# A change to a kernel

A Trainium2 kernel in raw Bass. Each change is traced through the code before it is run; then its result is given, and at the end why.

## The inputs

From the reference program:

~~~python
D_MODEL = 1024
BATCH = 1
SEQ = 1024
DEPTH = 1
CTX_LEN = 256
GRID_W = 64
N_MOD = 6
EPS = 1e-6
GLA_HEADS = 4
GLA_DK = 64
GLA_DV = 128
GLA_LR = 16
GLA_TAU = 16.0
GLA_CHUNK = 64
ML_HEADS = 4
ML_DH = 128
ML_CHUNK = 64
CONV_K = 3
N_GROUPS = 4
EXP_PER_GROUP = 8
N_EXPERTS = N_GROUPS * EXP_PER_GROUP
TOP_K = 2
D_EXPERT = 512
MOE_BLOCK = 128
GLA_QK_W = GLA_HEADS * GLA_DK
GLA_V_W = GLA_HEADS * GLA_DV
ML_W = ML_HEADS * ML_DH
MIX_W = GLA_V_W + ML_W
IN_SPLITS = (GLA_QK_W, GLA_QK_W, GLA_V_W, GLA_V_W, 2 * GLA_LR, 2 * ML_W, ML_W, ML_W, 2 * ML_HEADS, 2 * ML_HEADS)
IN_W = sum(IN_SPLITS)
MIX_WIDTH = 512
N_BRANCH = 4
MLA_HEADS = 8
QK_NOPE = 64
QK_ROPE = 32
V_HEAD = 64
Q_LORA = 384
KV_LORA = 256
ROPE_THETA = 10000.0
Q_BLOCK = 128
POOL_WINDOWS = (2, 4, 8, 16)
POOL_GROUP = MIX_WIDTH // 4
SSD_HEADS = 8
SSD_HEADDIM = 64
SSD_GROUPS = 2
SSD_STATE = 64
SSD_CHUNK = 128
CONV_WIDTH = 4
SSD_XBC = SSD_HEADS * SSD_HEADDIM + 2 * SSD_GROUPS * SSD_STATE
LRU_BLOCKS = 8
def setup_inputs(seed=0):
    out = dict(first_inputs(seed))
    for name, value in second_inputs(seed + 1).items():
        if name != "x":
            out[name + "_2"] = value
    return out
def setup_inputs(seed=0):
    import zlib
    import numpy as np
    out = dict(_drawn_inputs(seed))
    spreads = {}
    factors = {'ml_conv_b': 8.0,
     'ml_i_b': 8.0,
     'ml_norm_g': 3.014,
     'router_group_b': 3.49,
     'router_expert_b': 4.253,
     'q_norm_2': 8.0,
     'kv_norm_2': 8.0,
     'ssd_conv_b_2': 48.168,
     'ssd_d_2': 39.336,
     'lru_conv_b_2': 12.986,
     'lru_b_a_2': 200.0,
     'lru_b_i_2': 64.0,
     'g_ple_2': 200.0,
     'pool_scale_2': 5.961,
     'ssd_dt_bias_2': 64.0,
     'ssd_a_log_2': 8.0,
     'ssd_norm_2': 8.0,
     'lru_w_a_2': 2.925,
     'g_mlp_2': 3.628}
    for name, (base, spread) in spreads.items():
        noise = np.random.default_rng([zlib.crc32(name.encode()), seed]).standard_normal(out[name].shape)
        drawn = base * np.exp(spread * noise) if base else spread * noise
        out[name] = __import__('jax').numpy.asarray(drawn.astype(out[name].dtype))
    for name, factor in factors.items():
        out[name] = (out[name] * factor).astype(out[name].dtype)
    return out
~~~

## The kernel

This version passes the check below. Parts that the changes do not touch are left out, as marked.

~~~python
import math
from contextlib import ExitStack
import numpy as np
import concourse.bass as bass
from concourse import mybir
F32 = mybir.dt.float32
I32 = mybir.dt.int32
F32R = mybir.dt.float32r
U32 = mybir.dt.uint32
ALU = mybir.AluOpType
ACT = mybir.ActivationFunctionType
AX = mybir.AxisListType
P = 128
D = 1024
KD = D // P
SEQ, CTX = 1024, 256
# ... lines 17 to 27 left out
class Stage:
# ... lines 29 to 32 left out
    def __exit__(self, *a):
        if self.used and a[0] is None:
# ... lines 35 to 53 left out
def chunks_of(total, step=BANK):
    return [(a, min(step, total - a)) for a in range(0, total, step)]
# ... lines 56 to 101 left out
class Head:
    NT, SLABS, RING = 2 * KD, 4, 3
    PIECES = [(0, BANK), (BANK, BANK), (2 * BANK, CTX)]
    def __init__(self, nc, s, q, A, C, hh, hl, banks):
# ... lines 106 to 114 left out
        (self.c_in, self.silu, self.used, self.squared, self.gathered, self.summed, self.meant, self.rooted, self.inverted, self.scaled, self.own, self.made,
         self.high) = (s.sem("h_" + n) for n in (
             "c_in", "silu", "used", "squared", "gathered", "summed", "meant", "rooted", "inverted", "scaled", "own", "made", "high"))
        self.moved, self.turned = s.sem("h_moved"), s.sem("h_turned")
# ... lines 119 to 132 left out
    def scalar(self, act):
        S = self.nc.scalar
# ... lines 135 to 146 left out
        for n in range(self.SLABS):
            act.wait_ge(self.used, 2 * n + 2)
            S.activation(self.rows[:, n * BANK:(n + 1) * BANK], self.slab[n][0:2, :], ACT.Copy).then_inc(self.moved, 1)
        for i, (a, m) in enumerate(self.PIECES):
            for k in range(KD):
                n = i * KD + k
                act.wait_ge(self.made, n + 1)
                S.activation(self.h[0][:, k, a:a + m], self.y[n % 4][:, 0:m], ACT.Copy).then_inc(self.high, 1)
    def tensor(self, pe):
# ... lines 156 to 167 left out
        for n in range(self.NT):
            if n % 4 == 0:
                pe.wait_ge(self.moved, n // 4 + 1)
            mm = self.nc.tensor.transpose(self.pm[:, 2 * n:2 * n + 2], self.rows[:, n * P:(n + 1) * P], self.C["ident"][0:2, 0:2])
        mm.then_inc(self.turned, 1)
    def vector(self, dve):
# ... lines 174 to 203 left out
        for i, (a, m) in enumerate(self.PIECES):
            for k in range(KD):
# ... lines 206 to 212 left out
                V.tensor_scalar(y[:, BANK - m if i == 0 else 0:BANK if i == 0 else m], self.x[:, k, a:a + m], gain[:, 1, k:k + 1], shift[:, 0, k:k + 1], ALU.mult, ALU.add).then_inc(self.made, 1)
# ... lines 214 to 228 left out
class Inputs:
    def __init__(self, nc, s, A, R, hh, hl, banks):
# ... lines 231 to 236 left out
        self.filled, self.begun, self.taken, self.rounded, self.turned, self.placed = (
            s.sem("z_" + n) for n in ("filled", "begun", "taken", "rounded", "turned", "placed"))
        self.w_in, self.split, self.used, self.stored = s.sems("w_in", 2), s.sems("split", 2), s.sems("used", 2), s.sems("z_stored", 3)
        self.made = self.moved = 0
        self.first = len(self.pieces) - sum(map(sum, MEMORY_FILLS))
        self.bank = [i % 3 if i < self.first else i % 2 for i in range(len(self.pieces))]
# ... lines 243 to 269 left out
    def multiply(self, pe, count=1):
        for i in range(self.made, min(self.made + count, len(self.pieces))):
            n, a, m, last = self.pieces[i]
            j = n % 2
            pe.wait_ge(self.split[j], n // 2 + 1)
            earlier = [x for x in range(i) if self.bank[x] == self.bank[i]]
            if earlier:
                pe.wait_ge(self.taken, earlier[-1] + 1)
            if n == 0:
                self.head.ready(pe, i)
            out = self.banks[self.bank[i]][:, 0:m]
            for k in range(KD):
                part = slice(k * P, (k + 1) * P)
                mm = product3(self.nc, out, (self.high[j][:, part], self.low[j][:, part]), (self.h[0][:, k, a:a + m], self.h[1][:, k, a:a + m]), k == 0, k == KD - 1)
            mm.then_inc(self.used[j] if last else self.begun, 1)
            self.made += 1
    def rest(self, i):
        return self.A["ada_w"][Head.SLABS + i // 4][:, i % 4 * D:(i % 4 + 1) * D]
    def modulate(self, dve, count):
        for i in range(self.quarters, min(self.quarters + count, N_REST)):
# ... lines 290 to 301 left out
    def reduce(self, pe, out, count):
        for s in range(self.sums, min(self.sums + count, N_REST // 4)):
# ... lines 304 to 312 left out
    def arrived(self, eng, i):
# ... lines 314 to 316 left out
        else:
            eng.wait_ge(self.begun, sum(not p[3] for p in self.pieces[:i + 1]))
    def take(self, act, count, to=None):
        S = self.nc.scalar
        for i in range(self.moved, min(self.moved + count, len(self.pieces))):
            n, a, m, last = self.pieces[i]
            src = self.banks[self.bank[i]][:, 0:m]
            self.arrived(act, i)
            if i in self.slot:
                use = [x for x in self.slot if self.slot[x] == self.slot[i] and x < i]
                if use and max(use) in self.rows:
                    act.wait_ge(self.turned, self.rows.index(max(use)) + 1)
                if use and max(use) in self.out:
                    act.wait_ge(self.stored[self.slot[i]], 16 * sum(x in self.out for x in use))
                S.activation(self.ob[self.slot[i]][:, 0:m], src, ACT.Copy).then_inc(self.taken, 1)
            else:
                dst = to(n, a, m)
                for x, (d, lo, hi) in enumerate(dst):
                    ins = S.activation(d, src[:, lo:hi] if len(d.shape) == 2 else src[:, lo:hi].rearrange("p (r c) -> p r c", c=GRID_W), ACT.Copy)
                ins.then_inc(self.taken, 1)
            self.moved += 1
# ... lines 338 to 360 left out
class Embedding:
    UNITS = 2 * KD
    def __init__(self, nc, s, A, R, Z, hs, mem):
        self.nc, self.A, self.R, self.Z, self.mem, self.raw = nc, A, R, Z, mem, mem.emb_raw
        self.high, self.low = ([hs[:, x, k, 0:D] for k in range(4)] for x in range(2))
        self.arrived, self.rounded, self.split, self.made, self.taken = (s.sem("e_" + n) for n in ("arrived", "rounded", "split", "made", "taken"))
        self.stored = s.sems("e_stored", 3)
        self.multiplied = self.moved = 0
    def gpsimd(self, pool):
        A, g = self.A, self.nc.gpsimd
        parts = [A["pT"][:, 0, :], A["pT"][:, 1, :], *(A["w_ple"][4 * x:4 * x + 4, :, D:D + 2 * P].rearrange("n p c -> p n c") for x in range(2))]
        pool.wait_ge(self.mem.start, 2)
        for i, part in enumerate(parts):
# ... lines 374 to 376 left out
            pool.dma_start(raw if i < 2 else raw.rearrange("p (n c) -> p n c", n=4), part).then_inc(self.arrived, 16)
# ... lines 378 to 383 left out
    def multiply(self, pe, count):
        for m in range(self.multiplied, min(self.multiplied + count, self.UNITS)):
            n, c = divmod(m, 2)
            if m == 0:
                pe.wait_ge(self.split, 4)
                pe.wait_ge(self.Z.taken, len(self.Z.pieces))
            if m >= 2:
                pe.wait_ge(self.taken, m - 1)
            cut = slice(c * BANK, (c + 1) * BANK)
            for k in range(2):
                w = slice((n % 4 * 2 + k) * P, (n % 4 * 2 + k + 1) * P)
                x = 2 + n // 4
                mm = product3(self.nc, self.Z.banks[m % 2][:], (self.high[x][:, w], self.low[x][:, w]), (self.high[k][:, cut], self.low[k][:, cut]), k == 0, k == 1)
            mm.then_inc(self.made, 1)
            self.multiplied += 1
    def take(self, act, count):
        for m in range(self.moved, min(self.moved + count, self.UNITS)):
            n, c = divmod(m, 2)
            j = m % 3
            if m < 3:
                act.wait_ge(self.Z.stored[j], 16 * sum(self.Z.slot[i] == j for i in self.Z.out))
            else:
                act.wait_ge(self.stored[j], 16 * (m // 3))
            act.wait_ge(self.made, m + 1)
            self.nc.scalar.activation(self.Z.ob[j][:], self.Z.banks[m % 2][:], ACT.Copy).then_inc(self.taken, 1)
            act.wait_ge(self.taken, m + 1)
            act.dma_start(self.R["pw"][n][:, c * BANK:(c + 1) * BANK], self.Z.ob[j][:]).then_inc(self.stored[j], 16)
            self.moved += 1
# ... lines 412 to 464 left out
class Linear:
# ... lines 466 to 544 left out
        S, u = self.nc.scalar, self.u
# ... lines 546 to 550 left out
        S, g, u, f = self.nc.scalar, self.g, self.u, self.f
# ... lines 552 to 570 left out
    def step_tensor(self, pe, n, fills):
# ... lines 572 to 587 left out
        self.Z.multiply(pe, fills[0])
# ... lines 589 to 603 left out
        self.Z.multiply(pe, fills[1])
# ... lines 605 to 649 left out
class Memory:
    W = ML_D + 1
    def __init__(self, nc, s, q, A, R, Z, banks, C, earlier):
        self.nc, self.A, self.R, self.Z, self.C, self.earlier = nc, A, R, Z, C, earlier
# ... lines 654 to 658 left out
        with Stage(nc, q.name + "a") as t:
            self.ig, self.fg, self.t, self.unit = (t.sb(n, [64, TOT]) for n in ("ig", "fg", "t", "unit"))
# ... lines 661 to 683 left out
    def gates_vector(self, dve):
        V, st = self.nc.vector, Steps(dve, self.own)
        ig, fg, t, unit = self.ig, self.fg, self.t, self.unit
# ... lines 687 to 690 left out
        st.then(V.memset(unit[:], 1.0))
# ... lines 692 to 699 left out
        for d in range(2):
            for r, c, first in seg[d]:
                st.then(V.tensor_tensor_scan(out=t[r, c], data0=unit[r, c], data1=fg[r, c],
                                             initial=0.0 if first is None else t[r, 0:1], op0=ALU.mult, op1=ALU.add))
# ... lines 704 to 706 left out
        for d in range(2):
            for r, c, first in seg[d]:
                st.then(V.tensor_tensor_scan(out=fg[r, c], data0=ig[r, c], data1=ig[r, c],
                                             initial=0.0 if first is None else fg[r, 0:1], op0=ALU.max, op1=ALU.max))
# ... lines 711 to 718 left out
        S = self.nc.scalar
# ... lines 720 to 725 left out
        S = self.nc.scalar
# ... lines 727 to 743 left out
    def tensor(self, pe, fills):
# ... lines 745 to 750 left out
        for n in range(NCH):
# ... lines 752 to 766 left out
            Z.multiply(pe, fills[n][0])
            self.emb.multiply(pe, EMBED_FILLS[n][0])
# ... lines 769 to 773 left out
            Z.multiply(pe, fills[n][1])
            self.emb.multiply(pe, EMBED_FILLS[n][1])
# ... lines 776 to 789 left out
            Z.multiply(pe, fills[n][2])
            self.emb.multiply(pe, EMBED_FILLS[n][2])
    def scalar(self, act, fills):
        S, Z = self.nc.scalar, self.Z
        for n in range(NCH):
# ... lines 795 to 801 left out
            Z.take(act, fills[n][0] + fills[n][1])
            self.emb.take(act, EMBED_FILLS[n][0] + EMBED_FILLS[n][1])
            if i > 0:
                self.store(act, n - 1)
            Z.take(act, fills[n][2])
            self.emb.take(act, EMBED_FILLS[n][2])
# ... lines 808 to 816 left out
        both = lambda x: x[:, 0:2 * W].rearrange("p (d t) -> p d t", t=W)
# ... lines 818 to 886 left out
def first_scans(nc, A, R, mod, C):
    with Stage(nc, "zs") as s:
# ... lines 889 to 902 left out
        with nc.Block() as block:
# ... lines 904 to 940 left out
            def _(pe):
                head.tensor(pe)
                Z.multiply(pe, 4)
                for n in range(3):
                    lin.gates_tensor(pe, n)
                    Z.multiply(pe, 3)
                for x in range(12):
                    if x == 2:
                        lin.gates_tensor(pe, 3)
                    Z.multiply(pe, 1)
# ... lines 951 to 956 left out
                for x in range(12):
                    Z.multiply(pe, 1)
# ... lines 959 to 965 left out
                Z.multiply(pe, len(Z.pieces))
# ... lines 967 to 969 left out
            def _(act):
                head.scalar(act)
                Z.take(act, 4, lin.place)
                for n in range(2):
                    Z.take(act, 3, lin.place)
                    lin.gates_first(act, n)
                    lin.gates_second(act, n)
                Z.take(act, 3, lin.place)
                for x in range(12):
# ... lines 979 to 985 left out
                    Z.take(act, 1)
# ... lines 987 to 990 left out
                for n in range(NCH):
                    lin.kt_scalar(act, n)
                    Z.take(act, LINEAR_FILLS[n][0], lin.place)
# ... lines 994 to 996 left out
                    Z.take(act, LINEAR_FILLS[n][1], lin.place)
                lin.over(act)
                for x in range(12):
                    Z.take(act, 1)
# ... lines 1001 to 1007 left out
                Z.take(act, len(Z.pieces))
# ... lines 1009 to 1023 left out
class Bridge:
# ... lines 1025 to 1042 left out
        self.hot, self.both, self.cum = s.sb("hot", [P, NCX, 2, NE]), s.sb("both", [P, NCX, NE]), s.sb("cum", [P, NCX, NE])
# ... lines 1044 to 1179 left out
    def tensor(self, pe):
# ... lines 1181 to 1189 left out
        def unit(u):
            pe.wait_ge(self.split, u + 1)
            if u % KD == 0:
                pe.wait_ge(self.left, 4 * (u // KD) + 4)
            if u == 1:
                pe.wait_ge(self.bias_read, 1)
            if u >= self.NB:
                pe.wait_ge(self.x1_done, u - self.NB + 1)
            cut, j = self.half(u // KD), u % self.NW
            for k in range(KD):
                at = slice(k * P, (k + 1) * P)
                mm = product3(self.nc, self.banks[u % self.NB][:], (self.wh[j][:, at], self.wl[j][:, at]), (self.mixh[:, k, cut], self.mixl[:, k, cut]), k == 0, k == KD - 1)
            mm.then_inc(self.used, 1)
# ... lines 1203 to 1215 left out
        def total(c):
# ... lines 1217 to 1237 left out
        def count():
# ... lines 1239 to 1260 left out
        unit(0)
        for u in range(1, 8):
            if u <= 4:
                turn(u + 3)
            unit(u)
            logit(u - 1)
        unit(8)
        spread()
        logit(7)
        unit(9)
        total(0)
        logit(8)
        unit(10)
        logit(9)
        turn_logits(0)
        for u in range(11, 15):
            unit(u)
            logit(u - 1)
            rows(u - 11)
        unit(15)
        logit(14)
        logit(15)
        total(1)
# ... lines 1284 to 1288 left out
        count()
# ... lines 1290 to 1292 left out
        S = self.nc.scalar
# ... lines 1294 to 1662 left out
def experts(nc, A, R, C, B):
    U = 4 * D
    with Stage(nc, "ex") as s:
# ... lines 1666 to 1672 left out
        px, py, pg, pu, pt = s.ps("px", [P, 2 * BANK]), s.ps("py", [P, 2 * BANK]), s.ps("pg"), s.ps("pu"), s.ps("pt")
# ... lines 1674 to 1679 left out
        with nc.Block() as block:
            def count(eng):
                return eng.value_load(pairs[0:1, 0:1], min_val=NE // 2, max_val=NBLK // 2)
            @block.sync
            def _(sp):
                def unit(m, slot, e, part):
                    if not isinstance(m, int) or m >= 3:
                        sp.wait_ge(left, m * 2 - 4)
                    sp.dma_start(raw[slot][:], A["expert_w"][e * 3 + part]).then_inc(raw_in[slot], 16)
                first = sp.value_load(owner[0:1, 1:2], min_val=0, max_val=NE - 1)
                unit(2, 2, first, 0)
                unit(3, 0, 0, 2)
                n = count(sp)
                with sp.Fori(0, n) as i:
                    for j in range(2):
# ... lines 1695 to 1697 left out
                        unit(b * 3 + 4, 1, after, 1)
                        unit(b * 3 + 5, 2, later, 0)
                        unit(b * 3 + 6, 0, after, 2)
            @block.gpsimd
            def _(pool):
# ... lines 1703 to 1715 left out
                n = count(pool)
# ... lines 1717 to 1725 left out
            def _(pe):
# ... lines 1727 to 1731 left out
                def up(u, out, start, j, halves=(0, 1)):
                    for x_ in halves:
# ... lines 1734 to 1746 left out
                n = count(pe)
# ... lines 1748 to 1769 left out
            def _(act):
# ... lines 1771 to 1791 left out
                n = count(act)
# ... lines 1793 to 1818 left out
            def _(dve):
# ... lines 1820 to 1831 left out
                n = count(dve)
# ... lines 1833 to 1890 left out
class Join:
# ... lines 1892 to 2023 left out
        S = self.nc.scalar
# ... lines 2025 to 2052 left out
        weigh(7)
        for t in range(5, NCX):
            square(t)
        root(1)
        for k in range(KD):
            round_(1, k)
    def tensor(self, pe, unit):
        T, C = self.nc.tensor, self.C
        def turn(t):
            pe.wait_ge(self.mixed, t + 1)
            if t >= 2:
                pe.wait_ge(self.added, KD * (t - 1))
            for k in range(KD):
                mm = T.transpose(self.pt[t % 2][k // 4][:, k % 4 * P:(k % 4 + 1) * P], self.y[t % 2][:, k * P:(k + 1) * P], C["ident"][:])
            mm.then_inc(self.turned, 1)
        def sums(t):
            pe.wait_ge(self.squared, t + 1)
            if t == 4:
                pe.wait_ge(self.meant, 1)
            if t == 0:
                pe.wait_ge(self.own, 3)
            for k in range(KD):
                mm = T.matmul(self.ps[:, 2 * t:2 * t + 2], self.sq[t % 2][:, k * P:(k + 1) * P], self.w2[:, k, :], start=k == 0, stop=k == KD - 1)
            mm.then_inc(self.summed, 1)
        def spread(out, c, x):
            for t in range(4 * c, 4 * c + 4):
                T.matmul(out[:, t % 4 * P:(t % 4 + 1) * P], self.v2[:, t, x:x + 1].broadcast_to([P, P]), C["ident"][:], start=True, stop=True).then_inc(self.spread, 1)
        turn(0)
        turn(1)
        for t in range(2, 4):
            sums(t - 2)
            turn(t)
        sums(2)
        sums(3)
        turn(4)
        pe.wait_ge(self.inverted, 1)
        spread(self.pr[0], 0, 1)
        turn(5)
        unit(0)
        turn(6)
        turn(7)
        sums(4)
        sums(5)
        sums(6)
        sums(7)
# ... lines 2098 to 2106 stand in the diff
    def __init__(self, nc, s, A, R, h, banks):
        self.nc, self.R, self.h, self.total, self.banks = nc, R, h, 2 * N_UG, banks
# ... lines 2109 to 2115 stand in the diff
                sp.wait_ge(self.W.split[n % 2], n // 2)
            sp.dma_start(self.W.raw[n % 2][:], self.W.w[n]).then_inc(self.W.w_in[n % 2], 16)
    def fill(self, pool):
        self.nc.gpsimd.memset(self.W.one[:], 1.0).then_inc(self.W.filled, 1)
    def halve(self, pool, n):
        W, g, j = self.W, self.nc.gpsimd, n % 2
        pool.wait_ge(W.filled, 1)
        pool.wait_ge(W.w_in[j], 16 * (n // 2 + 1))
        if n >= 2:
            pool.wait_ge(W.used[j], n // 2)
        g.tensor_tensor(W.high[j][:], W.raw[j][:], W.one[:].broadcast_to([P, D]), ALU.mult).then_inc(W.rounded, 1)
# ... lines 2127 to 2139 stand in the diff
                if n == 0:
                    self.join.ready(pe, c, k)
                mm = product3(self.nc, self.banks[m % len(self.banks)][:], self.W.tile(n % 2, k), (self.h[0][:, k, cut], self.h[1][:, k, cut]),
                              k == 0, k == KD - 1)
                if k == KD - 1:
                    mm.then_inc(self.W.used[n % 2] if c else self.begun, 1)
    def multiply(self, pe, count=1):
        for m in range(self.made, min(self.made + count, self.total)):
# ... lines 2148 to 2153 stand in the diff
            if c:
                act.wait_ge(self.W.used[n % 2], n // 2 + 1)
            else:
                act.wait_ge(self.begun, n + 1)
                if n >= 2:
                    act.wait_ge(self.stored[n % 2], n // 2 * 16)
            self.nc.scalar.activation(self.ob[n % 2][:, c * BANK:(c + 1) * BANK], self.banks[m % len(self.banks)][:], ACT.Copy).then_inc(self.taken, 1)
            self.moved += 1
    def store(self, sp, n):
        sp.wait_ge(self.taken, 2 * n + 2)
        dst = self.R["u"][n] if n < N_U else self.R["gates"][n - N_U]
        sp.dma_start(dst, self.ob[n % 2][:]).then_inc(self.stored[n % 2], 16)
    def landed(self, eng, n):
        eng.wait_ge(self.stored[n % 2], (n // 2 + 1) * 16)
class Rope:
    def __init__(self, nc, s, A):
        self.nc, self.A = nc, A
        self.cos, self.sin, self.swap = s.sb("cos", [P, SEQ]), s.sb("sin", [P, SEQ]), s.sb("swap", [P, P])
        self.got, self.angled, self.own, self.done = s.sem("r_got"), s.sem("r_angled"), s.sem("r_own"), s.sem("r_done")
    def room(self, q):
        self.pos, self.inv = q.sb("pos", [P, SEQ], I32), q.sb("inv", [P, 1])
    def load(self, sp):
        sp.dma_start(self.pos[:], self.A["positions"].broadcast_to([P, SEQ])).then_inc(self.got, 16)
        sp.dma_start(self.inv[:], self.A["rope_inv"]).then_inc(self.got, 16)
        sp.dma_start(self.swap[:], self.A["swap"]).then_inc(self.got, 16)
    def vector(self, dve):
        V, st, cosf, sinf = self.nc.vector, Steps(dve, self.own), self.cos, self.sin
        dve.wait_ge(self.got, 48)
        st.then(V.tensor_copy(sinf[:], self.pos[:]))
        st.then(V.tensor_scalar(sinf[:], sinf[:], self.inv[:], None, ALU.mult))
        st.then(V.tensor_scalar(cosf[:], sinf[:], 1.0 / (2 * math.pi), None, ALU.mult))
        st.then(V.tensor_scalar(cosf[:], cosf[:], ROUND, None, ALU.add))
        st.then(V.tensor_scalar(cosf[:], cosf[:], ROUND, None, ALU.subtract))
        st.then(V.scalar_tensor_tensor(sinf[:], cosf[:], -TWO_PI_HI, sinf[:], ALU.mult, ALU.add))
        st.then(V.scalar_tensor_tensor(sinf[:], cosf[:], -TWO_PI_LO, sinf[:], ALU.mult, ALU.add))
        st.then(V.tensor_scalar(cosf[:], sinf[:], math.pi / 2, -2 * math.pi, ALU.is_gt, ALU.mult))
        st.then(V.scalar_tensor_tensor(cosf[:], sinf[:], math.pi / 2, cosf[:], ALU.add, ALU.add))
        st.then(V.tensor_scalar(cosf[:], cosf[:], 3.1415925, -3.1415925, ALU.min, ALU.max))
        V.tensor_scalar(sinf[:], sinf[:], 3.1415925, -3.1415925, ALU.min, ALU.max).then_inc(self.angled, 1)
    def scalar(self, act):
        act.wait_ge(self.angled, 1)
        self.nc.scalar.activation(self.cos[:], self.cos[:], ACT.Sin).then_inc(self.done, 1)
        self.nc.scalar.activation(self.sin[:], self.sin[:], ACT.Sin).then_inc(self.done, 1)
def conv_causal(V, st, out, x, w):
    st.then(V.tensor_scalar(out, x[:, 0:SEQ], w(0), None, ALU.mult))
# ... lines 2199 to 2201 left out
class Recurrence:
    FIRST, NEXT = 6, (4, 4, 4, 2)
    def __init__(self, nc, s, q, A, R, F, banks):
        self.nc, self.A, self.R, self.F, self.ps = nc, A, R, F, banks
# ... lines 2206 to 2261 left out
    def tensor(self, pe):
        self.F.multiply(pe, self.FIRST)
        for n in range(4):
# ... lines 2265 to 2270 left out
            self.F.multiply(pe, self.NEXT[n])
    def scalar(self, act, between):
        S, a, t, sp8 = self.nc.scalar, self.a, self.t, self.sp8
# ... lines 2274 to 2278 left out
        for n in range(4):
# ... lines 2280 to 2284 left out
            self.F.take(act, 1)
# ... lines 2286 to 2288 left out
            self.F.take(act, 1)
# ... lines 2290 to 2295 left out
            self.F.take(act, self.NEXT[n] - 2)
# ... lines 2297 to 2304 left out
class Pooling:
    def __init__(self, nc, s, q, A, R, F, banks, buf):
        self.nc, self.A, self.R, self.F, self.ps, self.buf = nc, A, R, F, banks, buf
# ... lines 2308 to 2310 left out
        self.got, self.u_in, self.pooled, self.summed, self.own, self.moved = (
            s.sem("p_" + n) for n in ("got", "u_in", "pooled", "summed", "own", "moved"))
# ... lines 2313 to 2338 left out
    def tensor(self, pe):
        self.F.multiply(pe, 4)
        for g in range(4):
            pe.wait_ge(self.pooled, g + 1)
            if g >= 2:
                pe.wait_ge(self.moved, 2 * (g - 1))
            for c in range(2):
                self.nc.tensor.matmul(self.ps[2 * (g % 2) + c][:], self.w[:, g, :], self.d[g % 2][:, c * BANK:(c + 1) * BANK], start=True, stop=True).then_inc(self.summed, 1)
            self.F.multiply(pe, 1)
    def scalar(self, act):
        self.F.take(act, 4)
        act.wait_ge(self.got, 48)
        for g in range(4):
            act.wait_ge(self.summed, 2 * g + 2)
            for c in range(2):
                self.nc.scalar.activation(self.d[g % 2][:, c * BANK:(c + 1) * BANK], self.ps[2 * (g % 2) + c][:], ACT.Copy, scale=self.sc[:, g:g + 1]).then_inc(self.moved, 1)
            self.F.take(act, 1)
            act.wait_ge(self.moved, 2 * g + 2)
# ... lines 2357 to 2360 left out
class StateSpace:
    def __init__(self, nc, s, q, A, R, F, banks, C, earlier):
        self.nc, self.A, self.R, self.F, self.ps, self.C, self.earlier = nc, A, R, F, banks, C, earlier
# ... lines 2364 to 2367 left out
        self.cw, self.cb, self.gn, self.ms = q.sb("cw", [P, 6, 4]), q.sb("cb", [P, 6]), q.sb("gn", [P, 4]), q.sb("ms", [P, NCK])
# ... lines 2369 to 2375 left out
        (self.got, self.x_in, self.dt_in, self.z_in, self.own, self.convd, self.silu, self.turned, self.moved, self.d_turned, self.ready, self.exped, self.summed,
         self.rowed, self.lready, self.lexped, self.masked, self.xb_done, self.y_done, self.z_silu, self.z_turned, self.gated, self.squared, self.rooted,
         self.scaled, self.o_turned, self.o_moved, self.stored, self.first, self.begun) = (s.sem("s_" + n) for n in (
             "got", "x_in", "dt_in", "z_in", "own", "convd", "silu", "turned", "moved", "d_turned", "ready", "exped", "summed", "rowed", "lready", "lexped",
             "masked", "xb_done", "y_done", "z_silu", "z_turned", "gated", "squared", "rooted", "scaled", "o_turned", "o_moved", "stored", "first", "begun"))
# ... lines 2381 to 2400 left out
    def vector(self, dve):
# ... lines 2402 to 2411 left out
        st.then(V.tensor_tensor(self.incl[:], C["earlier"][:], C["ident"][:], ALU.add))
# ... lines 2413 to 2432 left out
        dve.wait_ge(self.moved, NCK)
# ... lines 2434 to 2456 left out
        V.tensor_scalar(self.ms[:], self.ms[:], 1.0 / (SH * SHD), EPS, ALU.mult, ALU.add).then_inc(self.gated, 1)
        dve.wait_ge(self.rooted, 1)
        st.then(V.reciprocal(self.ms[:], self.ms[:]))
        for i in range(NCK):
            V.tensor_scalar(self.y[:, i], self.y[:, i], self.ms[:, i:i + 1], None, ALU.mult).then_inc(self.scaled, 1)
    def tensor(self, pe):
        mm_, ps, C = self.nc.tensor.matmul, self.ps, self.C
        turn = self.nc.tensor.transpose
        self.F.multiply(pe, 10)
# ... lines 2466 to 2472 left out
        self.F.multiply(pe, 2)
# ... lines 2474 to 2477 left out
        for i in range(NCK):
            if i >= 2:
                pe.wait_ge(self.moved, i - 1)
# ... lines 2481 to 2484 left out
            if i % 4 == 3:
                self.F.multiply(pe, 1)
# ... lines 2487 to 2493 left out
        pe.wait_ge(self.moved, NCK)
        rows(0)
        for i in range(NCK):
# ... lines 2497 to 2499 left out
            mm_(ps[3][:, 0:256], self.xo[r[0], 5, i * P:(i + 1) * P], self.S[r[0], 0:256], start=True, stop=True).then_inc(self.begun, 1)
            mm_(ps[4][:], self.bt[:, i], self.xb[:], start=True, stop=True).then_inc(self.summed, 1)
            pe.wait_ge(self.begun, i + 1)
            mm_(ps[3][:, 256:512], self.xo[r[1], 5, i * P:(i + 1) * P], self.S[r[1], 256:512], start=True, stop=True).then_inc(self.summed, 1)
            self.F.multiply(pe, 1)
# ... lines 2505 to 2511 left out
        self.F.multiply(pe, 1)
# ... lines 2513 to 2519 left out
        self.F.multiply(pe, 3)
        for i in range(NCK):
# ... lines 2522 to 2527 left out
            if i % 4 == 3:
                self.F.multiply(pe, 1)
    def scalar(self, act):
        S, ps = self.nc.scalar, self.ps
# ... lines 2532 to 2534 left out
        for n in range(6):
            self.F.take(act, 1 if n < 2 else 2)
# ... lines 2537 to 2543 left out
        self.F.take(act, 2)
        for i in range(NCK):
            act.wait_ge(self.turned, i + 1)
            S.activation(self.xt[:, i], ps[i % 2][:], ACT.Copy)
            S.activation(self.bt[:, i], ps[2 + i % 2][:, 0:P], ACT.Copy).then_inc(self.moved, 1)
            if i % 4 == 3:
                self.F.take(act, 1)
# ... lines 2551 to 2554 left out
        for i in range(NCK):
            act.wait_ge(self.lready, i + 1)
            S.activation(self.L[i % 2][:], self.L[i % 2][:], ACT.Exp).then_inc(self.lexped, 1)
            self.F.take(act, 1)
        act.wait_ge(self.z_in, 64)
        for n in range(4):
            S.activation(self.z[:, n, :], self.z[:, n, :], ACT.Silu).then_inc(self.z_silu, 1)
        self.F.take(act, 1)
        for i in range(NCK):
            act.wait_ge(self.gated, i + 1)
            S.activation(self.M[:].rearrange("p h t -> p (h t)")[:, i % 2 * BANK:(i % 2 + 1) * BANK], self.y[:, i], ACT.Square, accum_out=self.ms[:, i:i + 1]).then_inc(self.squared, 1)
            if i % 2:
                act.wait_ge(self.squared, i + 1)
        self.F.take(act, 3)
        act.wait_ge(self.gated, NCK + 1)
        S.activation(self.ms[:], self.ms[:], ACT.Sqrt).then_inc(self.rooted, 1)
        for i in range(NCK):
            act.wait_ge(self.o_turned, i + 1)
            for n in range(4):
                ins = S.activation(self.yT[:, n, i * P:(i + 1) * P], ps[2 + i % 2][:, n * P:(n + 1) * P], ACT.Copy, scale=self.gn[:, n:n + 1])
            ins.then_inc(self.o_moved, 1)
            if i % 4 == 3:
                self.F.take(act, 1)
        act.wait_ge(self.o_moved, NCK)
        act.dma_start(self.R["y"][8:12].rearrange("k p t -> p k t"), self.yT[:, 0:4, :]).then_inc(self.stored, 16)
    def over(self, eng):
        eng.wait_ge(self.stored, 16)
class Attention:
    QB = SEQ // P
    SCALE = (NOPE + ROPE) ** -0.5
    def __init__(self, nc, s, q, A, R, F, banks, C, rope, earlier):
        self.nc, self.A, self.R, self.F, self.ps, self.C, self.rope, self.earlier = nc, A, R, F, banks, C, rope, earlier
        self.q, self.k = [q.sb(f"q{j}", [P, SEQ]) for j in range(2)], [q.sb(f"k{j}", [P, SEQ]) for j in range(2)]
        self.v, self.cq, self.ckv, self.kr, self.t = (q.sb(n, [P, k, SEQ]) for n, k in (("v", 4), ("cq", 3), ("ckv", 2), ("kr", 1), ("t", 1)))
        self.v = self.v[:].rearrange("p k (c n) -> p (k c) n", c=2)
        self.kr, self.t = self.kr[:, 0], self.t[:, 0]
        self.wq, self.wk = [q.sb(f"wq{j}", [P, QL]) for j in range(2)], [q.sb(f"wk{j}", [P, KVL]) for j in range(2)]
        self.gq, self.gkv = q.sb("gq", [P, 3]), q.sb("gkv", [P, 2])
        self.pr, self.pT = [q.sb(f"pr{j}", [P, SEQ]) for j in range(2)], [q.sb(f"pT{j}", [P, SEQ]) for j in range(2)]
        self.o, self.yT = [q.sb(f"o{j}", [P, self.QB, P]) for j in range(2)], q.sb("yT", [P, SEQ])
        self.mx, self.sm = [q.sb(f"mx{j}", [P, 2]) for j in range(2)], [q.sb(f"sm{j}", [P, 2]) for j in range(2)]
        self.rs, self.sq, self.wv = self.pr, self.pT[0], self.pT[1][:].rearrange("p (n m) -> p n m", n=2)
        (self.got, self.w_in, self.squared, self.meaned, self.meant, self.rooted, self.normed, self.own, self.q_made, self.q_moved, self.swapped, self.turned_q,
         self.rotated, self.k_made, self.k_done, self.v_made, self.v_moved, self.scored, self.maxed, self.exped, self.turned, self.moved, self.summed,
         self.taken, self.o_turned, self.o_moved, self.stored) = (s.sem("a_" + n) for n in (
# ... lines 2600 to 2605 stand in the diff
        F.multiply(pe, 4)
        for c in range(2):
            for n in range(5):
                pe.wait_ge(self.squared, c * 5 + n + 1)
                mm_(ps[c if n < 3 else 2 + c][:], C["ones"][:], self.sq[:, (c * 5 + n) % 2 * BANK:((c * 5 + n) % 2 + 1) * BANK],
                    start=n in (0, 3), stop=n in (2, 4)).then_inc(self.meaned, 1)
        F.multiply(pe, 3)
        pe.wait_ge(self.normed, 5)
        pe.wait_ge(self.rope.done, 2)
        def query(h):
            pe.wait_ge(self.w_in, 32 * (h + 1))
            for c in range(2):
                for n in range(3):
                    mm = mm_(ps[c][:], self.wq[h % 2][:, n * P:(n + 1) * P], self.cq[:, n, c * BANK:(c + 1) * BANK], start=n == 0, stop=n == 2)
                mm.then_inc(self.q_made, 1)
        def swap(src):
            for c in range(2):
                mm = mm_(ps[2 + c][:], self.rope.swap[:], src[:, c * BANK:(c + 1) * BANK], start=True, stop=True)
            mm.then_inc(self.turned_q, 1)
        def key(h):
            for c in range(2):
                for n in range(2):
                    mm = mm_(ps[c][:], self.wk[h % 2][:, n * P:(n + 1) * P], self.ckv[:, n, c * BANK:(c + 1) * BANK], start=n == 0, stop=n == 1)
                mm.then_inc(self.k_made, 1)
        def score(n):
            h, b = divmod(n, self.QB)
            w = (b + 1) * P
            for x, (a, m) in enumerate(chunks_of(w)):
                mm = mm_(ps[x][:, 0:m], self.q[h % 2][:, b * P:(b + 1) * P], self.k[h % 2][:, a:a + m], start=True, stop=True)
            mm.then_inc(self.scored, 1)
        def pair(p):
            pe.wait_ge(self.taken, 16 * (p + 1))
            for b in range(self.QB):
                mm = turn(ps[2 + b // 4][:, b % 4 * P:(b % 4 + 1) * P], self.o[p % 2][:, b], C["ident"][:])
            mm.then_inc(self.o_turned, 1)
        def ready(h):
            pe.wait_ge(self.rotated, h + 2)
            pe.wait_ge(self.k_done, 2 * h + 2)
        swap(self.kr)
        for c in range(self.QB):
            if c >= 2:
                pe.wait_ge(self.v_moved, c - 1)
            for n in range(2):
                mm = mm_(ps[c % 2][:], self.ckv[:, n, c * P:(c + 1) * P], self.wv[:, n, :], start=n == 0, stop=n == 1)
            mm.then_inc(self.v_made, 1)
        pe.wait_ge(self.v_moved, self.QB)
        query(0)
        F.multiply(pe, 1)
        pe.wait_ge(self.q_moved, 2)
        pe.wait_ge(self.swapped, 1)
        swap(self.q[0])
        key(0)
        F.multiply(pe, 1)
        ready(0)
        score(0)
        for n in range(MH * self.QB):
            h, b = divmod(n, self.QB)
            last = b == self.QB - 1
            pe.wait_ge(self.exped, n + 1)
            pe.wait_ge(self.moved, self.T0[n])
            pe.wait_ge(self.o_moved, h // 2 * 2)
            if b == 0:
                pe.wait_ge(self.swapped, h + 2)
            for g in range(self.NT[b]):
                for x in range(4 * g, min(4 * g + 4, b + 1)):
                    mm = turn(ps[2 + g][:, (x - 4 * g) * P:(x - 4 * g + 1) * P], self.pr[n % 2][:, x * P:(x + 1) * P], C["ident"][:])
                mm.then_inc(self.turned, 1)
            if not last:
# ... lines 2674 to 2680 stand in the diff
                mm = mm_(ps[4][:, n % 2 * P:n % 2 * P + VH], self.pT[n % 2][:, x * P:(x + 1) * P], self.v[:, x, h * VH:(h + 1) * VH], start=x == 0, stop=x == b)
            mm.then_inc(self.summed, 1)
            if last:
                if h + 1 < MH:
                    pe.wait_ge(self.q_moved, 2 * h + 4)
                    swap(self.q[(h + 1) % 2])
                    key(h + 1)
                if h % 2:
# ... lines 2689 to 2695 stand in the diff
    def scalar(self, act):
        S, ps, F = self.nc.scalar, self.ps, self.F
        for e in self.earlier:
            e.over(act)
        for n in range(U_CQ, U_CQ + 5):
            F.landed(act, n)
        def weights(h):
            act.wait_ge(self.w_in, 32 * h)
            act.dma_start(self.wq[h % 2][:], self.A["w_uq"][h]).then_inc(self.w_in, 16)
            act.dma_start(self.wk[h % 2][:], self.A["w_uk"][h]).then_inc(self.w_in, 16)
        for dst, src in ((self.cq[:], self.R["u"][U_CQ:U_CQ + 3].rearrange("n p t -> p n t")), (self.ckv[:], self.R["u"][U_CKV:U_CKV + 2].rearrange("n p t -> p n t")),
                         (self.kr, self.R["u"][U_KR]), (self.gq[:], self.A["q_norm"]), (self.gkv[:], self.A["kv_norm"]), (self.wv, self.A["w_uv"])):
            act.dma_start(dst, src).then_inc(self.got, 16)
        weights(0)
        F.take(act, 4)
        act.wait_ge(self.got, 96)
        for c in range(2):
            for n in range(5):
                m = c * 5 + n
                src = self.cq[:, n] if n < 3 else self.ckv[:, n - 3]
                if m >= 2:
                    act.wait_ge(self.meaned, m - 1)
                S.activation(self.sq[:, m % 2 * BANK:(m % 2 + 1) * BANK], src[:, c * BANK:(c + 1) * BANK], ACT.Square).then_inc(self.squared, 1)
        for w in range(2):
            act.wait_ge(self.meant, 2 * w + 2)
            S.activation(self.rs[w][:], self.rs[w][:], ACT.Sqrt).then_inc(self.rooted, 1)
        F.take(act, 3)
        for c in range(self.QB):
            act.wait_ge(self.v_made, c + 1)
            S.activation(self.v[:, c, :], ps[c % 2][:], ACT.Copy).then_inc(self.v_moved, 1)
        def query(h):
            for c in range(2):
                act.wait_ge(self.q_made, 2 * h + c + 1)
                S.activation(self.q[h % 2][:, c * BANK:(c + 1) * BANK], ps[c][:], ACT.Copy).then_inc(self.q_moved, 1)
        def weigh(n):
            w = (n % self.QB + 1) * P
            act.wait_ge(self.maxed, n + 1)
            for x, (a, m) in enumerate(chunks_of(w)):
                ins = S.activation(self.pr[n % 2][:, a:a + m], ps[x][:, 0:m], ACT.Exp, bias=self.mx[n % 2][:, 1:2], scale=self.SCALE,
                                   accum_out=self.sm[n % 2][:, x:x + 1])
            ins.then_inc(self.exped, 1)
        def pair(p):
            act.wait_ge(self.o_turned, p + 1)
            if p:
                act.wait_ge(self.stored, 16 * p)
            for x in range(2):
                S.activation(self.yT[:, x * BANK:(x + 1) * BANK], ps[2 + x][:], ACT.Copy).then_inc(self.o_moved, 1)
            act.wait_ge(self.o_moved, 2 * p + 2)
            act.dma_start(self.R["y"][p], self.yT[:]).then_inc(self.stored, 16)
        query(0)
# ... lines 2746 to 2751 stand in the diff
            for g in range(self.NT[b]):
                m = min(4, b + 1 - 4 * g)
                act.wait_ge(self.turned, self.T0[n] + g + 1)
                S.activation(self.pT[n % 2][:, g * BANK:g * BANK + m * P], ps[2 + g][:, 0:m * P], ACT.Copy).then_inc(self.moved, 1)
            if not last:
# ... lines 2757 to 2767 stand in the diff
                        weights(h + 2)
    def vector(self, dve):
        V, ps, st = self.nc.vector, self.ps, Steps(dve, self.own)
        for w, width in enumerate((QL, KVL)):
            for c in range(2):
                dve.wait_ge(self.meaned, c * 5 + (3, 5)[w])
                V.tensor_scalar(self.rs[w][:, c * BANK:(c + 1) * BANK], ps[2 * w + c][:], 1.0 / width, EPS, ALU.mult, ALU.add).then_inc(self.meant, 1)
        for w, (src, kt, gain) in enumerate(((self.cq, 3, self.gq), (self.ckv, 2, self.gkv))):
            dve.wait_ge(self.rooted, w + 1)
            st.then(V.reciprocal(self.rs[w][:], self.rs[w][:]))
            for n in range(kt):
                V.scalar_tensor_tensor(src[:, n], src[:, n], gain[:, n:n + 1], self.rs[w][:], ALU.mult, ALU.mult).then_inc(self.normed, 1)
        def rotate(x, n):
            dve.wait_ge(self.turned_q, n + 1)
            dve.wait_ge(self.rotated, n)
            for c in range(2):
                ins = V.tensor_tensor(self.t[:, c * BANK:(c + 1) * BANK], ps[2 + c][:], self.rope.sin[:, c * BANK:(c + 1) * BANK], ALU.mult)
            ins.then_inc(self.swapped, 1)
            st.then(V.tensor_tensor(x, x, self.rope.cos[:], ALU.mult))
            dve.wait_ge(self.swapped, n + 1)
            V.tensor_tensor(x, x, self.t, ALU.add).then_inc(self.rotated, 1)
        def key(h):
            dve.wait_ge(self.rotated, 1)
            for c in range(2):
                dve.wait_ge(self.k_made, 2 * h + c + 1)
                V.tensor_tensor(self.k[h % 2][:, c * BANK:(c + 1) * BANK], ps[c][:], self.kr[:, c * BANK:(c + 1) * BANK], ALU.add).then_inc(self.k_done, 1)
        def greatest(n):
            b = n % self.QB
            w = (b + 1) * P
            mx, S = self.mx[n % 2], ps[b // 4]
            dve.wait_ge(self.scored, n + 1)
            at = w - P - b // 4 * BANK
            st.then(V.tensor_tensor(S[:, at:at + P], S[:, at:at + P], self.C["cutq"][:], ALU.add))
            if b < 4:
                st.then(V.reduce_max(mx[:, 0:1], S[:, 0:w], AX.X))
            else:
                V.reduce_max(mx[:, 0:1], ps[0][:], AX.X)
                st.then(V.reduce_max(mx[:, 1:2], S[:, 0:w - BANK], AX.X))
                st.then(V.tensor_tensor(mx[:, 0:1], mx[:, 0:1], mx[:, 1:2], ALU.max))
            V.tensor_scalar(mx[:, 1:2], mx[:, 0:1], -self.SCALE, None, ALU.mult).then_inc(self.maxed, 1)
        rotate(self.kr, 0)
        rotate(self.q[0][:], 1)
        key(0)
        greatest(0)
        for n in range(MH * self.QB):
            h, b = divmod(n, self.QB)
            last = b == self.QB - 1
# ... lines 2815 to 2832 left out
def mixers(nc, A, R, C, h, gains):
    with Stage(nc, "m") as s:
        banks = [s.ps(f"b{j}") for j in range(8)]
        F, rope = Projection(nc, s, A, R, h, banks[5:8]), Rope(nc, s, A)
# ... lines 2837 to 2847 left out
        with nc.Block() as block:
# ... lines 2849 to 2879 left out
            def _(pe):
                join.tensor(pe, lambda *ms: F.unit(pe, *ms))
# ... lines 2882 to 2885 left out
                F.multiply(pe, N_UG * 2)
            @block.scalar
            def _(act):
                join.scalar(act)
                F.take(act, lru.FIRST)
# ... lines 2891 to 2894 left out
                F.take(act, N_UG * 2)
# ... lines 2896 to 2904 left out
def merge(nc, A, R, high, rest):
    with Stage(nc, "me") as s:
# ... lines 2907 to 2915 left out
        total = 4 * KD
        with nc.Block() as block:
# ... lines 2918 to 2920 left out
            def _(sp):
                sp.dma_start(yr[:], y_of(BRANCHES[0])).then_inc(y_in, 16)
                for n in range(total):
# ... lines 2924 to 2931 left out
                    if n % KD == 2 and n + KD < total:
# ... lines 2933 to 2938 left out
            def _(pe):
                for n in range(total):
# ... lines 2941 to 2955 left out
            def _(act):
# ... lines 2957 to 2961 left out
                for n in range(total):
                    act.wait_ge(g_in[n % 4], 16 * (n // 4 + 1))
                    nc.scalar.activation(g[n % 4][:], g[n % 4][:], ACT.Sigmoid).then_inc(gated, 1)
                    if n % KD == 5 and n + KD < total:
                        halve(n // KD + 1)
                    if n >= total - KD + 1:
                        k = n - (total - KD) - 1
                        act.wait_ge(added, total - 2 * KD + k + 1)
                        nc.scalar.activation(high[:, k], acc[:, k], ACT.Copy).then_inc(rounded, 1)
                act.wait_ge(added, total - KD)
                nc.scalar.activation(high[:, KD - 1], acc[:, KD - 1], ACT.Copy).then_inc(rounded, 1)
            @block.vector
            def _(dve):
# ... lines 2975 to 2983 left out
                for n in range(total):
# ... lines 2985 to 3014 left out
class Tail:
# ... lines 3016 to 3040 left out
    def order(self):
        units = [(self.WO, c, 0, n) for c in range(2) for n in range(KD)]
        parts = [(c, q) for c in range(2) for q in range(4)]
        for x, (c, q) in enumerate(parts):
            units += [(self.UP, c, q, n) for n in range(1 if x else 0, KD)]
            units.append((self.UP, *parts[x + 1], 0) if x + 1 < len(parts) else (self.GATE, 0, 0, 0))
# ... lines 3047 to 3137 left out
        S = self.nc.scalar
# ... lines 3139 to 3398 left out
~~~

## The check

Each version is built for the chip and then run in the instruction-level simulator with its race detector on. The run must end, and the outputs must be finite and agree with the reference within bounds. A version can fail by a data race, a semaphore race, a deadlock, NaN or inf, wrong values, a read of memory that it has not written, or a refusal by the build. The simulator fills memory that was never written with NaN and refuses most reads of bytes that still belong to an earlier tile.

## Change 1, to the kernel above

~~~diff
--- before.py
+++ after.py
@@ -2098,9 +2098,9 @@
         pe.wait_ge(self.inverted, 2)
         spread(self.pr[1], 1, 1)
         pe.wait_ge(self.added, KD * NCX)
-        unit(1, 2)
         for c in range(2):
             spread(self.pf[c], c, 0)
+        unit(1, 2)
     def ready(self, pe, c, k):
         pe.wait_ge(self.low_odd if k % 2 else self.low_even, 4 * c + k // 2 + 1)
 class Projection:
@@ -2109,7 +2109,7 @@
         self.W = Weights(nc, s, A["w_ug"], D, N_UG)
         self.ob = [s.sb(f"ob{j}", [P, SEQ]) for j in range(2)]
         self.begun, self.taken, self.stored = s.sem("begun"), s.sem("u_taken"), s.sems("u_stored", 2)
-        self.made = self.moved = 0
+        self.made = self.moved = self.parts = 0
     def load(self, sp, n):
         if n < N_UG:
             if n >= 2:
@@ -2127,13 +2127,13 @@
         pool.wait_ge(W.rounded, n + 1)
         g.tensor_tensor(W.low[j][:], W.raw[j][:], W.high[j][:].bitcast(F32), ALU.subtract).then_inc(W.split[j], 1)
     AHEAD = 3
-    def unit(self, pe, *ms):
-        for m in ms:
+    def unit(self, pe, *ms, part=None):
+        for m in ms if part != 1 else ():
             if m % 2 == 0:
                 pe.wait_ge(self.W.split[m // 2 % 2], m // 4 + 1)
             if m >= len(self.banks):
                 pe.wait_ge(self.taken, m - len(self.banks) + 1)
-        for k in range(KD):
+        for k in range(KD) if part is None else range(part * KD // 2, (part + 1) * KD // 2):
             for m in ms:
                 n, c = divmod(m, 2)
                 cut = slice(c * BANK, (c + 1) * BANK)
@@ -2148,6 +2148,10 @@
             if m >= self.AHEAD:
                 self.unit(pe, m)
             self.made += 1
+    def halves(self, pe, count):
+        for x in range(self.parts, min(self.parts + count, 2 * (self.total - self.made))):
+            self.unit(pe, self.made + x // 2, part=x % 2)
+            self.parts += 1
     def take(self, act, count=1):
         for m in range(self.moved, min(self.moved + count, self.total)):
             n, c = divmod(m, 2)
@@ -2600,6 +2604,7 @@
              "got", "w_in", "squared", "meaned", "meant", "rooted", "normed", "own", "q_made", "q_moved", "swapped", "turned_q", "rotated", "k_made", "k_done",
              "v_made", "v_moved", "scored", "maxed", "exped", "turned", "moved", "summed", "taken", "o_turned", "o_moved", "stored"))
         self.NT = [-(-(b + 1) // 4) for b in range(self.QB)]
+        self.fills = [2 - b % 2 for b in range(self.QB)]
         self.T0 = [sum(self.NT[x % self.QB] for x in range(n)) for n in range(MH * self.QB + 1)]
     def tensor(self, pe):
         mm_, ps, C, turn, F = self.nc.tensor.matmul, self.ps, self.C, self.nc.tensor.transpose, self.F
@@ -2674,7 +2679,7 @@
                 score(n + 1)
             elif h + 1 < MH:
                 query(h + 1)
-            F.multiply(pe, 1)
+            F.halves(pe, self.fills[b])
             pe.wait_ge(self.moved, self.T0[n + 1])
             pe.wait_ge(self.taken, n)
             for x in range(b + 1):
@@ -2689,7 +2694,7 @@
                     if h + 1 < MH:
                         pe.wait_ge(self.swapped, h + 3)
                     pair(h // 2)
-                F.multiply(pe, 1)
+                F.halves(pe, 2)
                 if h + 1 < MH:
                     ready(h + 1)
                     score(n + 1)
@@ -2746,6 +2751,11 @@
         F.take(act, 2)
         weigh(0)
         weights(1)
+        begun, made = 0, F.moved
+        def take(parts):
+            nonlocal begun
+            begun += parts
+            F.take(act, made + begun // 2 - F.moved)
         for n in range(MH * self.QB):
             h, b = divmod(n, self.QB)
             last = b == self.QB - 1
@@ -2757,11 +2767,11 @@
                 weigh(n + 1)
             elif h + 1 < MH:
                 query(h + 1)
-            F.take(act, 1)
+            take(self.fills[b])
             if last:
                 if h % 2:
                     pair(h // 2)
-                F.take(act, 1)
+                take(2)
                 if h + 1 < MH:
                     weigh(n + 1)
                     if h + 2 < MH:
~~~

### Trace

**Step 1. The hunks.**
- a) `Join.tensor`: `unit(1, 2)` moves behind the two `spread(self.pf[c], c, 0)` calls. It touches Projection units 1 and 2, `pf`, and semaphore `spread`.
- b) `Projection.__init__`: new counter `self.parts = 0`.
- c) `Projection.unit`: new `part`. Waits are skipped for part 1, and k runs over half of KD.
- d) `Projection.halves`: new. It calls `unit` in halves and advances only `self.parts`.
- e) `Attention.__init__`: `fills = [2, 1, 2, 1, 2, 1, 2, 1]`.
- f) `Attention.tensor`: `F.multiply(pe, 1)` becomes `F.halves(pe, self.fills[b])`, and at a head's end `F.halves(pe, 2)`.
- g) `Attention.scalar`: a local `take(parts)` replaces both `F.take(act, 1)` calls.

**Step 2. Hunk a.** Can the moved spreads overwrite something still read, or starve a waiter? The `spread` increments keep their order: pr[0], pr[1], pf[0], pf[1]. `pe.wait_ge(self.added, KD * NCX)` still stands before both. Unit 1 is n=0, c=1, so it calls `ready` and waits on the low halves. The spreads now do not wait for those, so they come sooner and a consumer of `pf` cannot starve. Whether `pf` shares a bank with `pr` is decided by a left-out line, so that point stays open.

**Step 3. Hunk c, one unit in two halves.** For part 0, k is 0..3; for part 1, `range(8 // 2, 16 // 2)` is 4..7. `product3` gets `k == 0` only in part 0 and `k == KD - 1` only in part 1. So one accumulation group stays open across attention matmuls in between.

The Trainium skill's PSUM page says a first matmul clears bits over the written bank and quadrants only. Units use `banks[m % 3]` of `banks[5:8]`. The attention matmuls use `ps[0]` to `ps[4]`, and three banks are reserved for F. If attention receives the first five, as its indices suggest, the open group is undisturbed. The constructor call is left out.

Are the waits right? Part 0 waits `split` on an even m, and `taken` to m-2. Part 1 follows on the same queue. The increment on `used` or `begun` comes only at k=7, in part 1. This half closes.

**Step 4. Counts in the loop, PE against ACT.** Before the loop PE does 4+3+1+1 = 9 units and ACT takes 4+3+2 = 9. So both stand at one base, called M, with `F.made == F.moved == M`, provided the earlier stages match. Recurrence matches at 6+14 = 20 (the first take, `lru.FIRST`, is in `mixers`). Pooling matches at 8. StateSpace has 10+2+2+8+1+3+2 = 28 multiplied and 10+2+2+8+1+3+2 = 28 taken.

With those three ahead of it, M is 20+8+28+9 = 65.

First trips: n=0 does 2 halves, unit M; ACT has `begun` 2 and takes M+1-M = 1. At n=1 one half is done; `begun` is 3 and `3 // 2` is 1, so ACT takes 0. At n=2 two halves are done, completing M+1; `begun` is 5 and ACT takes 1. At b=7, 1 and then 2 halves follow. A head has 12+2 = 14 halves, 7 units. Eight heads ask for 112 halves, 56 units. ACT never asks for a unit whose part 1 PE has not issued at the matching place. The loop itself does not deadlock.

**Step 5. Which counter records the units done by halves?** In `halves`:
`for x in range(self.parts, min(self.parts + count, 2 * (self.total - self.made)))`, `self.unit(pe, self.made + x // 2, part=x % 2)`, `self.parts += 1`.
`self.made` must stay at M here, since it is the base. After the loop nothing in `Attention.tensor` moves it: the printed method ends at `score(n + 1)`, and `def scalar` follows directly. So on leaving, `made` is still 65 and `parts` is up to 112.

**Step 6. Who uses `made` next?** `mixers` keeps, behind the left-out lines, `F.multiply(pe, N_UG * 2)`. `multiply` runs `for m in range(self.made, min(self.made + count, self.total))`. That is m = 65 up to total-1.

Could the range be empty? Only if total ≤ 65. Total is `2 * N_UG`. N_UG includes the gate tiles, which `merge` reads as `total = 4 * KD` = 32, plus the u tiles: attention alone has 6, pooling 4 and StateSpace 6 for x and 4 for z. So total is at least 104. With attention in another position, the next `multiply` would restart from its base just the same. On the printed lines the units done in halves are issued again.

**Step 7. What does the repeat collide with?** Take attention last and trip n=63. PE issues one half, finishing unit 119 if total allows. The final `multiply` then starts unit 65, bank 65 % 3 = 2, the bank of 119. Its wait is `self.taken` ≥ 65-3+1 = 63, met long ago; unit 119 waited only for `taken` ≥ 117, which covers units 0 to 116.

ACT's copy of 119, `activation(self.ob[...], self.banks[m % 3][:], ACT.Copy)`, comes in `take(1)` at n=63, after ACT's last `moved` increment in the loop. PE's later waits in that trip are `moved` to T0[64], `taken` from the attention outputs, and `pair`; none needs ACT's copy of 119. So PE's write of bank 2 and ACT's read of it have no order.

The PSUM page calls TensorE writing while ScalarE reads one bank and quadrant a collision.

**Step 8. Other effects of the repeat.** Unit 65 is n=32, c=1 and increments `used[0]` again; unit 66 increments `begun` again. The weights in the slot are by then those of a later tile, so repeated results are wrong for their m, and a late gate tile may be stored wrong. These are semaphore and value faults behind the same cause. No wait of the repeat exceeds a reached count, so a hang does not follow.

**Step 9. Hunk g, negative counts.** `F.take(act, made + begun // 2 - F.moved)` with the total reached gives an empty range, since the upper limit is `min(..., self.total)`. `nonlocal begun` binds the method's local. It closes.

**Step 10. Weighing.** The halves are consistent among themselves. The counter `made` is never advanced past them, so the closing `F.multiply(pe, N_UG * 2)` re-runs dozens of units into banks that ScalarE is still draining. The first fault expected is the unordered write against the ACT read in F's banks. The extra `used` and `begun` increments and wrong gate values rank behind. The open `pf` question in step 2 would also be a data race. The forecast is a failure by a data race.

Verdict before the run: it fails with a data race (chance of passing: 6 in 100).

### Result

The version failed with a data race.

~~~text
PsumBankConflict: PSUM bank conflict (core 0): PE WRITE(m_b7) and the earlier Activation READ(m_b7) both use PSUM bank 7, partitions 0-31, and nothing orders them: the earlier instruction is Activation instruction #1424 and engine PE is only synchronized with Activation instructions through #1423.
Prior Instruction I-16517 : ACT Activation wait:S[m_used1]>=30 out=[dt.float32@m_ob1_set+512:[[1024, 128], [1, 512]]] in=[dt.float32@m_b7_set:[[512, 128], [1, 512]], 0, 1, 0] func=ActivationFunctionType.Copy  update:S[m_u_taken]++1
Current Instruction I-14030 :  PE Matmult wait:S[m_u_taken]>=63 out=[dt.float32@m_b7_set:[[512, 128], [1, 512]]] in=[dt.float32r@b2_high_set+512:[[8192, 128], [1, 512]], dt.float32r@m_high0_set:[[1024, 128], [1, 128]]] start_tensor_calc=True stop_tensor_calc=False tile_size=(128, 128) tile_position=(0, 0) 
~~~

## Trying a fix

Steps 5 to 7 found this. The PE matmul waiting `m_u_taken` >= 63 is repeated unit 65; the Activation read, waiting `m_used1` >= 30, is the copy of unit 119 from `m_b7`. `halves` must advance `made` itself, so every later `multiply` starts past its units.

~~~diff
--- before.py
+++ after.py
@@ -2150,7 +2150,8 @@
             self.made += 1
     def halves(self, pe, count):
-        for x in range(self.parts, min(self.parts + count, 2 * (self.total - self.made))):
-            self.unit(pe, self.made + x // 2, part=x % 2)
-            self.parts += 1
+        for x in range(min(count, 2 * (self.total - self.made) - self.parts)):
+            self.unit(pe, self.made, part=self.parts)
+            self.made += self.parts
+            self.parts = 1 - self.parts
     def take(self, act, count=1):
         for m in range(self.moved, min(self.moved + count, self.total)):
~~~

`parts` now alternates 0 and 1, and `made` moves after each second half, so the loop issues the same halves and ends at 65 + 56 = 121 or at the total. The closing `multiply` starts there. The counts on ACT already match. The remaining risk is a fault hidden behind the first one, such as a late wait in a left-out line; the `pf` spreads ran earlier without a message. Chance of passing: 91 in 100.

The patched version passed the check.

The patched version passed, which confirms that the repeated units were the fault; it was not run on a chip. The patch cures it: `halves` now moves `made` itself, so the closing `multiply` starts behind the units issued by halves. No wait is added and no part of the change is given up. Advancing `made` once at the end of `Attention.tensor`, by half of the old `parts`, should also serve. The moved `pf` spreads were not tested alone.

## Why change 1 failed

The deciding rule is in the Trainium skill's page "PSUM — Partial Sum Buffer": two engines may not use one bank and quadrant unordered. Before the change these lines were safe because `multiply` advances `made` with every unit, so the closing call could not repeat one. The page says that the hardware does not arbitrate and that colliding reads mostly get wrong data, so on a chip ACT's copy could be wrong when the accesses overlap (not run).

The trace in hindsight. The forecast was right, and by the real cause, which steps 5 to 7 decided.

Steps 2, 3, 4, 6 and 7 rested partly on left-out lines: the place of `pf`, the banks handed to attention, the order of the stages and N_UG. The patched version keeps the moved spreads and the split units and passes, which settles the first two doubts for the simulator only. The message bears out the other two as far as the case needs them, since ACT copies unit 119 and the repeat starts at unit 65.

The extra `used` and `begun` counts and the wrong values of step 8 were never reached (not run). The patched version does not have them, since `made` becomes 121, or the total if that is smaller, before the closing `multiply`.

To carry over. When a second routine issues units from a shared base counter but advances a counter of its own, find every later reader of the base, a closing drain call above all, and check that the base has been moved past the units already issued.
